# A change to a kernel

A Trainium2 kernel in raw Bass. Each change is traced through the code before it is run; then its result is given, and at the end why.

## The inputs

From the reference program:

~~~python
D_MODEL = 1024
BATCH = 1
SEQ = 256
DEPTH = 2
N_NSA_HEADS = 8
N_NSA_KV = 2
NSA_GROUP = N_NSA_HEADS // N_NSA_KV
N_SB_HEADS = 4
N_FOX_HEADS = 4
HEAD_DIM = D_MODEL // (N_NSA_HEADS + N_SB_HEADS + N_FOX_HEADS)
MIX_WIDTH = (N_NSA_HEADS + N_SB_HEADS + N_FOX_HEADS) * HEAD_DIM
ROPE_DIM = HEAD_DIM // 4
ROPE_THETA = 500000.0
CMP_BLOCK = 32
CMP_STRIDE = 16
CMP_HIDDEN = HEAD_DIM
SEL_BLOCK = 64
SEL_TOPK = 16
WINDOW = 512
Q_BLOCK = 128
SEL_Q_BLOCK = 32
MEM_LEN = 256
N_MEM_HEADS = 4
MEM_HEAD_DIM = 64
D_FF = 2816
CONV_WIDTH = 3
EPS = 1e-6
NSA_Q = N_NSA_HEADS * HEAD_DIM
NSA_KV = N_NSA_KV * HEAD_DIM
NSA_GATES = 3 * N_NSA_HEADS
SB_W = N_SB_HEADS * HEAD_DIM
FOX_W = N_FOX_HEADS * HEAD_DIM
IN_COLS = NSA_Q + 6 * NSA_KV + NSA_GATES + 3 * SB_W + 3 * FOX_W + N_FOX_HEADS
GRID_W = 64
CTX_LEN = 256
N_MIXERS = 2
RET_HEADS = 4
RET_QK_DIM = D_MODEL // RET_HEADS
RET_V_DIM = 2 * D_MODEL // RET_HEADS
RET_CHUNK = 128
DECAY_EXP_FWD = 5.0
DECAY_EXP_BWD = 5.5
def setup_inputs(seed=0):
    out = dict(first_inputs(seed))
    for name, value in second_inputs(seed + 1).items():
        if name != "x":
            out[name + "_2"] = value
    return out
def setup_inputs(seed=0):
    import zlib
    import numpy as np
    out = dict(_drawn_inputs(seed))
    spreads = {}
    factors = {'norm_mix': 3.144,
     'b_forget': 3.522,
     'cmp_pe_k': 8.0,
     'norm_cross': 8.0,
     'norm_mem': 8.0,
     'conv_b': 4.748,
     'norm_mix_2': 3.9,
     'norm_ffn_2': 6.535,
     'final_norm_2': 2.715}
    for name, (base, spread) in spreads.items():
        noise = np.random.default_rng([zlib.crc32(name.encode()), seed]).standard_normal(out[name].shape)
        drawn = base * np.exp(spread * noise) if base else spread * noise
        out[name] = __import__('jax').numpy.asarray(drawn.astype(out[name].dtype))
    for name, factor in factors.items():
        out[name] = (out[name] * factor).astype(out[name].dtype)
    return out
~~~

## The kernel

This version passes the check below. Parts that the changes do not touch are left out, as marked.

~~~python
import numpy as np
from contextlib import ExitStack
import concourse.bass as bass
from concourse import mybir
S = 256
D = 1024
KB = D // 128
DEPTH = 2
DH = 64
D_FF = 2816
FB = D_FF // 128
NC_BLK = 16
N_CMP = 15
CMP_L = 32
IN_COLS = 2844
EPS = 1e-6
NEG = -1e30
PIECE = 1024
# ... lines 19 to 46 stand in the diff
    return _v[0] - n
V_MIX = _take(2 * KB)
V_CROSS = _take(2 * KB)
V_MEM = _take(2 * KB)
V_FFN = _take(2 * KB)
V_CW = _take(DEPTH * 2 * FB * 3)
# ... lines 53 to 60 stand in the diff
V_CW2 = _take(3 * KB)
V_FINAL = _take(KB)
V_FINAL1 = _take(KB)
NV = _v[0]
_v[0] = 0
C_ID = _take(128)
C_ONES = _take(128)
# ... lines 68 to 76 left out
NCONST = _v[0]
def constants():
    c = np.zeros((128, NCONST), np.float32)
    p = np.arange(128)[:, None]
    f = np.arange(128)[None, :]
    c[:, C_ID:C_ID + 128] = p == f
    c[:, C_ONES:C_ONES + 128] = 1
    c[:, C_ROT:C_ROT + 128] = (-1.0 * ((f % 64 < 8) & (p == f + 8)) + 1.0 * ((f % 64 >= 8) & (f % 64 < 16) & (p == f - 8)))
    c[:, C_TRI:C_TRI + 128] = p <= f
    c[:, C_NTRI:C_NTRI + 128] = -1.0 * (p >= f)
    c[:, C_NONE:C_NONE + 128] = -1
    c[:, C_MQK:C_MQK + 128] = np.where(f > p, NEG, 0)
    c[:, C_MKQ:C_MKQ + 128] = np.where(p >= f, NEG, 0)
    for qt in range(2):
        n = np.arange(NC_BLK)[None, :]
        ok = (n < N_CMP) & (16 * n + CMP_L - 1 <= qt * 128 + p)
        c[:, C_CMP + qt * NC_BLK:C_CMP + (qt + 1) * NC_BLK] = np.where(ok, 0, NEG)
    for j in range(4):
        for g in range(2):
            c[:, C_BM + 2 * j + g] = (np.arange(128) // NC_BLK == g * 4 + j) & (np.arange(128) % NC_BLK < N_CMP)
    c[:, C_EPS] = EPS
    return c
def rope_first():
    inv = 500000.0 ** (-np.arange(8, dtype=np.float64) / 8)
    ang = inv[:, None] * np.arange(S)[None, :]
    cos, sin = np.ones((64, S)), np.zeros((64, S))
    cos[0:8], cos[8:16], sin[0:8], sin[8:16] = np.cos(ang), np.cos(ang), np.sin(ang), np.sin(ang)
    t = np.stack([np.concatenate([a, a]) for a in (cos, sin)], 1)
    return np.ascontiguousarray(t.astype(np.float32))
def rope_second():
    inv = 10000.0 ** (-np.arange(64, dtype=np.float64) / 64)
    t = np.arange(S)
    out = np.zeros((128, 4, S))
    for half, pos in enumerate((t // 64, t % 64)):
        ang = inv[:, None] * pos[None, :]
        out[:, half] = np.concatenate([np.cos(ang)] * 2)
        out[:, 2 + half] = np.concatenate([np.sin(ang)] * 2)
    p, f = np.arange(128)[:, None], np.arange(128)[None, :]
    rot = -1.0 * (p == f + 64) + 1.0 * (p == f - 64)
    return np.ascontiguousarray(np.concatenate([rot, out.reshape(128, -1)], 1).astype(np.float32))
def decays():
    out = np.zeros((RET_HEADS, 128, 4, S))
    i = np.arange(S)[None, :]
    j = np.arange(S)[:, None]
    for h in range(RET_HEADS):
        lf, lb = np.log1p(-2.0 ** (-5.0 - h)), np.log1p(-2.0 ** (-5.5 - h))
        own = np.where(i >= j, np.exp(np.maximum(i - j, 0) * lf), 0) + np.where(j >= i, np.exp(np.maximum(j - i, 0) * lb), 0)
        ctx = np.exp((i + 1.0 + S - 1 - j) * lf) + np.exp((S - i + j) * lb)
        out[h] = np.concatenate([own, ctx]).reshape(4, 128, S).transpose(1, 0, 2)
    return np.ascontiguousarray(out.astype(np.float32))
class Chain:
    def __init__(self, eng, sem):
        self.eng, self.sem, self.n, self.i, self.per = eng, sem, 0, None, 0
    def value(self):
        return self.n if self.i is None else self.i * self.per + self.n
    def link(self, ins):
        ins.then_inc(self.sem, 1)
        self.n += 1
        self.eng.wait_ge(self.sem, self.value())
    def enter(self, i, per):
        self.i, self.per, self.n_in = i, per, self.n
# ... lines 138 to 144 stand in the diff
    ctx = ExitStack()
    with ctx:
        def sb(name, shape, dt=F32):
            return ctx.enter_context(nc.sbuf_tensor(name, shape, dt))
        def sem(name):
            return ctx.enter_context(nc.semaphore(name))
        ring = sb("ring", [128, RING, PIECE])
# ... lines 152 to 160 left out
        vecs = sb("vecs", [128, NV])
        const = sb("const", [128, NCONST])
        identb = sb("identb", [128, 128], BF16)
        mqkb = sb("mqkb", [128, 128], BF16)
        mkqb = sb("mkqb", [128, 128], BF16)
        rope1 = sb("rope1", [128, 2, S])
        gw = sb("gw", [128, KB, 28])
        gwh = sb("gwh", [128, KB, 28], F32R)
        gwl = sb("gwl", [128, KB, 28], F32R)
        gates = sb("gates", [128, 2, 24])
        fu = sb("fu", [128, 2, 4])
# ... lines 172 to 174 left out
        CC = sb("CC", [128, S])
        w2bd = sb("w2bd", [128, 2, 128])
        hidk = sb("hidk", [128, NC_BLK])
        hidv = sb("hidv", [128, 8, NC_BLK])
        kcmp = sb("kcmp", [128, NC_BLK])
        VCb = sb("VCb", [128, 4, 128])
        cs = sb("cs", [128, 2, 8, NC_BLK])
        cmx = sb("cmx", [128, 2, 8])
        mq = sb("mq", [128, 2, S])
        mk = sb("mk", [128, 2, S])
        Vm = sb("Vm", [128, 4, 128])
        nmax = sb("nmax", [128, 2, 2])
        sums = sb("sums", [128, 2, 2])
        rinv = sb("rinv", [128, 2, 2])
# ... lines 189 to 196 stand in the diff
        arena_at = nc.sbuf_base
        sb("arena", [128, ARENA // 4])
        def at(name, shape, kb, dt=F32):
            return nc.alloc_sbuf_tensor_at(name, shape, dt, offset=arena_at + kb * 1024)
        P = at("P", [128, 22, S], 0)
        memT = at("memT", [128, KB, S], 0)
        Vt = at("Vt", [128, 12, 128], 22)
# ... lines 204 to 218 stand in the diff
        acc = [ctx.enter_context(nc.psum_tensor(f"acc{i}", [128, 512], F32)) for i in range(4)]
        proj = [ctx.enter_context(nc.psum_tensor(f"proj{i}", [128, 512], F32)) for i in range(2)]
        ob = [ctx.enter_context(nc.psum_tensor(f"ob{i}", [128, 512], F32)) for i in range(2)]
        misc = ob[1]
        ident = const[:, C_ID:C_ID + 128]
        ones = const[:, C_ONES:C_ONES + 128]
        eps = const[:, C_EPS:C_EPS + 1]
        in_x, in_mem, in_vec, in_const, in_ctx = (sem(n) for n in ("in_x", "in_mem", "in_vec", "in_const", "in_ctx"))
        in_rope1, in_rope2, in_gw, in_w1, in_w2 = (sem(n) for n in ("in_rope1", "in_rope2", "in_gw", "in_w1", "in_w2"))
        in_decay = [sem("in_decay0"), sem("in_decay1")]
        arrived = [sem(f"arrived{r}") for r in range(RING)]
        loaded = sem("loaded")
        consumed = sem("consumed")
        wh_ready = sem("wh_ready")
        mm_done = sem("mm_done")
# ... lines 234 to 238 left out
        setup_a, setup_v, setup_p = sem("setup_a"), sem("setup_v"), sem("setup_p")
        gwh_ready, gwl_ready, gate_mm, gates_ready, fa_ready, fl_ready, fw_ready, cc_mm, cc_ready = (
            sem(n) for n in ("gwh_ready", "gwl_ready", "gate_mm", "gates_ready", "fa_ready", "fl_ready", "fw_ready", "cc_mm", "cc_ready"))
        rope_mm, cos_done, rope_done = sem("rope_mm"), sem("cos_done"), sem("rope_done")
        turn_mm, turned = sem("turn_mm"), sem("turned")
        kb_ready, hid_mm, hid_ready, cmp_mm, kc_ready, vc_ready = (
            sem(n) for n in ("kb_ready", "hid_mm", "hid_ready", "cmp_mm", "kc_ready", "vc_ready"))
        cs_mm, cs_ready, ce_ready, pc_ready, pct_mm, pct_ready = (
            sem(n) for n in ("cs_mm", "cs_ready", "ce_ready", "pc_ready", "pct_mm", "pct_ready"))
        sc_ready, max_ready, exp_ready, p_ready, t_mm, pt_ready, pv_done = (
            sem(n) for n in ("sc_ready", "max_ready", "exp_ready", "p_ready", "t_mm", "pt_ready", "pv_done"))
        ln_ready, sp_ready, cut_ready = (sem(n) for n in ("ln_ready", "sp_ready", "cut_ready"))
# ... lines 251 to 258 stand in the diff
        block = ctx.enter_context(nc.Block())
        def units_first():
            out = []
            for j in range(4):
                for g in range(2):
                    for branch in (1, 2):
                        out.append(dict(kind="soft", b=j, g=g, q=P[64 * g:64 * g + 64, j, :],
                                        k=P[64 * g:64 * g + 64, 8 + branch, :], v=2 * (branch - 1),
                                        gate=(g * 4 + j) * 3 + branch, first=False))
# ... lines 268 to 277 left out
        def finish(units):
            for n, u in enumerate(units):
                u["ends"] = n + 1 == len(units) or units[n + 1]["b"] != u["b"]
                u["starts"] = n == 0 or units[n - 1]["b"] != u["b"]
# ... lines 282 to 287 stand in the diff
        VMEM = {"full": Vm}
        def loop(eng, steps, step, chain=None, per=0, peel=False):
            if peel:
# ... lines 291 to 329 left out
        def _(act):
            A = nc.scalar.activation
            chain = Chain(act, a_chain)
# ... lines 333 to 336 left out
            def weights(k, evac=None, per=0, peel=False, before=None, tail=None):
                st = TABLE[k]
                def step(i, last):
                    for s in range(2):
                        if last and s == 1 and tail:
                            tail()
                        act.wait_ge(mm_done, i * 2 + (st["p0"] + s + 1))
                        if before:
                            before(i, s)
                        if not last:
                            split(next_piece(st, i, s), s)
                        elif k + 1 < len(TABLE):
                            split(TABLE[k + 1]["r0"] + s, s)
                        if evac:
                            evac(i, s)
                loop(act, st["steps"], step, chain, per, peel)
                if evac:
                    n["q"] += st["steps"]
# ... lines 355 to 357 left out
            def copy_to(dst, scale=1.0):
                def evac(i, s):
# ... lines 360 to 372 left out
            def norm(src, shift=None, sel=0, final=False, squared=False, ahead=None, ahead_wait=None):
                m = n["norm"]
                if not squared:
                    for kb in range(KB):
                        square(src, m, kb)
                act.wait_ge(sq_used, 8 * m + 8)
                A(rms[:], misc[:, 0:S], ACT.Sqrt, bias=eps, scale=1.0 / D).then_inc(rms_ready, 1)
                n["norm"] += 1
                if final:
                    return
                m = n["split"]
                n["split"] += 1
                for kb in range(KB):
                    act.wait_ge(t_ready, 8 * m + kb + 1)
                    A(AH[:, kb, sel, :], scr2[:, kb % 4, :], ACT.Identity,
                      bias=0.0 if shift is None else shift[:, kb:kb + 1]).then_inc(nh_ready, 1)
                    if kb == 0 and ahead_wait:
                        ahead_wait()
                    if ahead is not None:
                        square(ahead, n["norm"], kb)
            def x_is(count):
                act.wait_ge(x_ready, count)
            def attend(units):
                u0, U = n["u"], len(units)
                def exps(v):
# ... lines 398 to 410 left out
                    for qt, (c, w) in enumerate(((0, 256), (256, 256)) if un["kind"] == "full" else ((0, 128), (128, 256))):
                        ins = A(scr1[:, 2 * (u % 2):2 * (u % 2) + 2, :].rearrange("p a n -> p (a n)")[:, c:c + w],
                                acc[u % 2][:, c:c + w], ACT.Exp, bias=nmax[:, u % 2, qt:qt + 1],
                                accum_out=sums[:, u % 2, qt:qt + 1])
# ... lines 415 to 441 left out
            A(identb[:], ident, ACT.Copy)
# ... lines 443 to 449 stand in the diff
                else:
                    act.wait_ge(in_x, 16)
                    split(0, 0)
                    split(1, 1)
            for i in range(DEPTH):
                k0 = i * len(FIRST)
                if i:
                    act.wait_ge(nl_ready, 8 * n["norm"])
                    act.dma_start(memT[:], memT_d).then_inc(in_mem, 16)
# ... lines 459 to 520 left out
                def up(step, s):
# ... lines 522 to 526 left out
                    cb = vecs[:, bass.ds(V_CB + i * 2 * FB + j, 1)]
# ... lines 528 to 530 left out
                    if s == 1:
                        act.wait_ge(bank_free[0], step + (n["q"] + 2))
                        A(cv[:, 0, :], cv[:, 0, :], ACT.Silu).then_inc(silu_ready, 1)
# ... lines 534 to 538 left out
                upper(FB - 1, n["pair"] + FB)
                n["pair"] += FB
                weights(k0 + 7, tail=squares(2) if i == DEPTH - 1 else None)
# ... lines 542 to 548 stand in the diff
                        A(cv[:, 0, :], proj[0][:, 0:S], ACT.Silu).then_inc(bank_free[0], 1)
# ... lines 550 to 552 left out
                act.preload_act_table(ACT.Silu)
                weights(k, swiglu)
                weights(k + 1, tail=squares(1))
# ... lines 556 to 567 stand in the diff
                A(G2[:, i * 2 + s, :], proj[s][:, 0:S], ACT.Silu).then_inc(bank_free[s], 1)
            act.preload_act_table(ACT.Silu)
            weights(K + 1, gate)
            def keys(i, s):
                A(K2[:, i * 2 + s, :], proj[s][:], ACT.Copy, scale=256 ** -0.5).then_inc(bank_free[s], 1)
            weights(K + 2, keys)
            def values(i, s):
                act.wait_ge(turn_mm, i * 2 + (4 * DEPTH + s - 1))
# ... lines 576 to 579 left out
            for h in range(RET_HEADS):
                if h + 1 < RET_HEADS:
                    if h:
                        act.wait_ge(ret_w, 2 * h)
                    act.dma_start(D2[:, (h + 1) % 2, :], decay_d[h + 1]).then_inc(in_decay[(h + 1) % 2], 16)
                o = ob if h % 2 == 0 else proj
                for b in range(2):
                    act.wait_ge(ret_o, h + 1)
                    A(scr2[:, 2 * b:2 * b + 2, :].rearrange("p a n -> p (a n)"), o[b][:], ACT.Square).then_inc(ret_sq, 1)
                act.wait_ge(ret_ms, h + 1)
                A(rms[:], acc[2][:, 0:S], ACT.Sqrt, bias=eps, scale=1.0 / 512).then_inc(ret_rms, 1)
                act.wait_ge(ret_t, h + 1)
                A(AH[:, 2 * h:2 * h + 2, :, :].rearrange("p a b n -> p (a b) n"), G2[:, 4 * h:4 * h + 4, :], ACT.Copy).then_inc(ret_h, 1)
# ... lines 593 to 599 stand in the diff
                    act.wait_ge(bank_free[1], i + (q + 1))
                    A(cv[:, 0, :], proj[0][:, 0:S], ACT.Copy).then_inc(bank_free[0], 1)
            weights(K + 7, conv_in)
            q2 = n["q"]
            act.wait_ge(bank_free[1], q2 + 1)
            def conv_gate(i, s):
                A(cv[:, s, :], CU[:, i * 2 + s, 1:S + 1], ACT.Copy,
                  scale=vecs[:, bass.ds(i * 2 + (V_CW2 + KB + s), 1)]).then_inc(tap_ready, 1)
# ... lines 608 to 616 left out
        def _(dve):
            V = nc.vector
            chain = Chain(dve, v_chain)
            n = dict(norm=0, split=0, q=0, u=0, soft=0, stick=0, o=0, tap=0, pair=0, gated=0, x=0, bank=0)
            def split(r, p, s):
                dve.wait_ge(wh_ready, p + 1)
                V.tensor_tensor(WL[:, s, :], ring[:, r % RING, :], WH[:, s, :].bitcast(F32), ALU.subtract).then_inc(consumed, 1)
# ... lines 624 to 636 stand in the diff
                    dve.wait_ge(bank_done, n["bank"])
                    if gate is None:
                        V.tensor_tensor(x[:, 2 * b:2 * b + 2, :], x[:, 2 * b:2 * b + 2, :],
                                        acc[b][:].rearrange("p (a n) -> p a n", a=2), ALU.add).then_inc(x_ready, 1)
                        n["x"] += 1
                        continue
                    for kb in (2 * b, 2 * b + 1):
                        V.scalar_tensor_tensor(out=x[:, kb, :], in0=acc[b][:, kb % 2 * S:kb % 2 * S + S], scalar=gate[:, kb:kb + 1],
# ... lines 645 to 655 stand in the diff
                    for s in range(2):
                        if last and s == 1 and into_x:
                            residual(gate)
                        if before:
                            dve.wait_ge(mm_done, i * 2 + (st["p0"] + s + 1))
                            before(i, s)
                        if not last:
                            split(next_piece(st, i, s), i * 2 + (st["p0"] + 2 + s), s)
                        elif k + 1 < len(TABLE):
                            split(TABLE[k + 1]["r0"] + s, TABLE[k + 1]["p0"] + s, s)
                        if evac:
                            if not before:
                                dve.wait_ge(mm_done, i * 2 + (st["p0"] + s + 1))
# ... lines 669 to 687 stand in the diff
                dve.wait_ge(fh_ready, count)
                V.tensor_tensor(FL[:, step, :], prod[:], FH[:, step, :].bitcast(F32), ALU.subtract).then_inc(fl2_ready, 1)
            def norm(src, gain, sel=0, shift=None, final=None):
# ... lines 691 to 718 left out
            def attend(units):
# ... lines 720 to 723 left out
                def first(v):
# ... lines 725 to 747 left out
                            ins = V.tensor_scalar(p, p, r, gates[:, qt, un["gate"]:un["gate"] + 1], ALU.mult, ALU.mult)
# ... lines 749 to 772 left out
            for i in range(DEPTH):
                k0 = i * len(FIRST)
# ... lines 775 to 779 left out
                    dve.wait_ge(in_x, 16)
# ... lines 781 to 791 stand in the diff
                chain.link(V.tensor_tensor(fu[:], misc[:, 0:56].rearrange("p (t c) -> p t c", t=2)[:, :, 24:28],
                                           vecs[:, V_BF + 4 * i:V_BF + 4 * i + 4].unsqueeze(1).to_broadcast([128, 2, 4]), ALU.add))
                V.scalar_tensor_tensor(out=fa[:], in0=fu[:], scalar=-1.0, in1=fu[:], op0=ALU.mult, op1=ALU.max).then_inc(fa_ready, 1)
                dve.wait_ge(fl_ready, i + 1)
                chain.link(V.scalar_tensor_tensor(out=fw[:, :, 32:36], in0=fu[:], scalar=0.0, in1=fl[:], op0=ALU.min, op1=ALU.subtract))
                V.tensor_scalar(fw[:, :, 0:4], fw[:, :, 32:36], -1.0, None, ALU.mult).then_inc(fw_ready, 1)
                for part, (b0, nb, banks) in enumerate(((0, 4, (0, 1)), (8, 3, (2, 3)))):
                    dve.wait_ge(rope_mm, 2 * i + part + 1)
                    for c, bank in enumerate(banks):
                        w = min(2, nb - 2 * c)
                        V.tensor_tensor(scr1[:, 2 * c:2 * c + w, :], acc[bank][:, 0:w * S].rearrange("p (a n) -> p a n", a=w),
                                        rope1[:, 1, :].unsqueeze(1).to_broadcast([128, w, S]), ALU.mult).then_inc(v_chain, 1)
                        chain.n += 1
                    dve.wait_ge(v_chain, chain.n)
# ... lines 806 to 811 stand in the diff
                                const[:, C_BM:C_BM + 8].rearrange("p (j g) -> p j g", g=2).unsqueeze(3).to_broadcast([128, 4, 2, 64]),
                                ALU.mult).then_inc(vc_ready, 1)
# ... lines 814 to 821 left out
                V.tensor_tensor(cs[:], cs[:], cmx[:].unsqueeze(3).to_broadcast([128, 2, 8, NC_BLK]), ALU.subtract).then_inc(cs_ready, 1)
                dve.wait_ge(ce_ready, i + 1)
                chain.link(V.tensor_reduce(cmx[:], cs[:], AX.X, ALU.add))
                chain.link(V.tensor_scalar(cmx[:], cmx[:], 1e-30, None, ALU.max))
                chain.link(V.reciprocal(cmx[:], cmx[:]))
# ... lines 827 to 833 stand in the diff
                attend(units_memory())
                weights(k0 + 5, into_x=True)
                norm(x, vecs[:, V_FFN + i * KB:V_FFN + (i + 1) * KB])
                def up(step, s):
# ... lines 838 to 844 left out
                    if s == 1:
# ... lines 846 to 849 left out
                        V.tensor_tensor(prod[:], cv[:, 0, :], cv[:, 1, :], ALU.mult).then_inc(prod_ready, 1)
# ... lines 851 to 854 left out
                dve.wait_ge(prod_ready, n["pair"] + FB)
                lower(FB - 1, n["gated"] + FB)
# ... lines 857 to 879 stand in the diff
                    if s == 0:
# ... lines 881 to 883 left out
                    V.tensor_tensor(prod[:], cv[:, 0, :], proj[1][:, 0:S], ALU.mult).then_inc(bank_free[1], 1)
                def swiglu(step, s):
                    if s == 1:
# ... lines 887 to 896 stand in the diff
            n["q"] += 4 + 8 + 4
            st = TABLE[K + 3]
            def turned_out(i, s, m):
                dve.wait_ge(turn_mm, m)
                V.tensor_copy(V2[:, :, bass.ds(i * 256 + s * 128, 128)], acc[s][:].rearrange("p (a n) -> p a n", a=4)).then_inc(turned_v, 1)
# ... lines 902 to 937 left out
            for h in range(RET_HEADS):
# ... lines 939 to 945 left out
                dve.wait_ge(ret_rms, h + 1)
                chain.link(V.reciprocal(rstd[:], rms[:]))
                g4 = G2[:, 4 * h:4 * h + 4, :]
                V.tensor_tensor(g4, g4, rstd[:].unsqueeze(1).to_broadcast([128, 4, S]), ALU.mult).then_inc(ret_t, 1)
                dve.wait_ge(ret_h, h + 1)
                hi = AH[:, 2 * h:2 * h + 2, :, :].rearrange("p a b n -> p (a b) n")
# ... lines 952 to 960 stand in the diff
                    dve.wait_ge(bank_free[0], i + (q + 2))
                    V.tensor_tensor(CU[:, i, 1:S + 1], cv[:, 0, :], proj[1][:, 0:S], ALU.mult).then_inc(bank_free[1], 1)
            dve.wait_ge(setup_p, 2 + DEPTH)
            weights(K + 7, conv_in)
            dve.wait_ge(bank_free[1], n["q"] + 1)
            def conv_gate(i, s):
# ... lines 967 to 971 left out
                V.tensor_tensor(prod[:], cv[:, s, :], proj[s][:, 0:S], ALU.mult).then_inc(bank_free[s], 1)
            def conv_lower(i, s):
                dve.wait_ge(fh_ready, i * 2 + (n["gated"] + s + 1))
                V.tensor_tensor(FL[:, i * 2 + s, :], prod[:], FH[:, i * 2 + s, :].bitcast(F32), ALU.subtract).then_inc(fl2_ready, 1)
# ... lines 976 to 982 stand in the diff
        def _(pool):
            G = nc.gpsimd
            G.memset(w2bd[:], 0.0).then_inc(p_chain, 1)
            pool.wait_ge(p_chain, 1)
            pool.sem_inc(setup_p, 1)
            links = 1
# ... lines 989 to 999 stand in the diff
                    pe0 = V_PE + (2 * i + which) * CMP_L
                    G.memset(out[:, :, N_CMP:NC_BLK], 0.0).then_inc(p_chain, 1)
                    for half in range(2):
                        G.tensor_tensor(out[:, 16 * half:16 * half + 16, 0:N_CMP], rows[:, :, half:half + N_CMP],
                                        vecs[:, pe0 + 16 * half:pe0 + 16 * half + 16].unsqueeze(2).to_broadcast([128, 16, N_CMP]),
                                        ALU.add).then_inc(p_chain, 1)
                    pool.wait_ge(p_chain, links + 3)
                    pool.sem_inc(kb_ready, 1)
# ... lines 1008 to 1018 left out
                for v, un in enumerate(units_first()):
                    if un["kind"] == "stick":
# ... lines 1021 to 1024 left out
                        G.affine_select(out=d, in_=d, pattern=[[0, 2], [1, 128]], compare_op=ALU.is_gt, fill=0.0,
                                        base=0, channel_multiplier=-1).then_inc(cut_ready, 1)
# ... lines 1027 to 1041 left out
        def _(pe):
            T = nc.tensor
            n = dict(norm=0, split=0, q=0, u=0, soft=0, o=0, bank=0)
            def mm(out, lhsT, rhs, start, stop):
                return T.matmul(out, lhsT, rhs, start=start, stop=stop, skip_group_check=True)
# ... lines 1047 to 1050 left out
            def norm(split=True):
                m = n["norm"]
                n["split"] += split
                for kb in range(KB):
                    pe.wait_ge(sq_ready, 8 * m + kb + 1)
                    mm(misc[:, 0:S], ones, scr1[:, kb % 4, :], kb == 0, kb == KB - 1).then_inc(sq_used, 1)
                n["norm"] += 1
            def make(k, hi, lo, w=S, fresh=False):
# ... lines 1059 to 1072 left out
                def first_step():
# ... lines 1074 to 1083 left out
                    for s in range(2):
                        pe.wait_ge(consumed, piece_place(st, 0, s) + 1)
# ... lines 1086 to 1092 stand in the diff
                    step(0)
                if st["steps"] > alone:
# ... lines 1095 to 1097 left out
            def add(k, hi, lo, after_first=None):
# ... lines 1099 to 1225 left out
            for i in range(DEPTH):
                k0 = i * len(FIRST)
# ... lines 1228 to 1307 left out
                pe.wait_ge(ol_ready, n["o"])
                add(k0 + 5, lambda s0, s: AH[:, s0 * 2 + s, 0, :], lambda s0, s: AL[:, s0 * 2 + s, 0, :])
# ... lines 1310 to 1322 stand in the diff
                make(k, X(AH), X(AL), fresh=True)
                add_gated(k + 1, gated - FB, FB)
# ... lines 1325 to 1424 left out
    kb, nb = w.shape[0] // 128, w.shape[1] // 128
# ... lines 1426 to 1432 left out
def layout(inp):
# ... lines 1434 to 1440 left out
    pieces = {}
    for i in range(DEPTH):
# ... lines 1443 to 1448 left out
        pieces["mq", i] = outputs_first(a["w_mq"][i])
        pieces["mo", i] = inputs_first(a["w_mo"][i])
# ... lines 1451 to 1457 stand in the diff
    pieces["rq", 0], pieces["rk", 0], pieces["rv", 0], pieces["rg", 0] = r[0:8], r[8:16], r[16:32], r[32:48]
    pieces["ro", 0] = inputs_first(a["ret_w_o_2"][0])
    c = outputs_first(a["conv_w_in_2"][0])
    pieces["cx", 1] = np.stack([c[8:16], c[16:24]], 1).reshape(16, 128, PIECE)
# ... lines 1462 to 1483 stand in the diff
    v[:, V_BF:V_BF + 8] = a["b_forget"].reshape(1, -1)
    for i in range(DEPTH):
        for which, name in ((0, "cmp_pe_k"), (1, "cmp_pe_v")):
            at = V_PE + (2 * i + which) * CMP_L
# ... lines 1488 to 1491 left out
    gw = np.stack([np.concatenate([a["w_in"][i][:, 1280:1304], a["w_in"][i][:, f0:]], 1).reshape(KB, 128, 28).transpose(1, 0, 2)
                   for i in range(DEPTH)])
# ... lines 1494 to 1500 stand in the diff
    from concourse.bass_utils import run_bass_kernel_spmd
# ... lines 1502 to 1509 left out
~~~

## The check

Each version is built for the chip and then run in the instruction-level simulator with its race detector on. The run must end, and the outputs must be finite and agree with the reference within bounds. A version can fail by a data race, a semaphore race, a deadlock, NaN or inf, wrong values, a read of memory that it has not written, or a refusal by the build. The simulator fills memory that was never written with NaN and refuses most reads of bytes that still belong to an earlier tile.

## Change 1, to the kernel above

~~~diff
--- before.py
+++ after.py
@@ -19,28 +19,34 @@
 RING = 8
 LAG = 5
 RET_HEADS = 4
-FIRST = [("q", 8, 2), ("kv", 14, 2), ("mkv", 4, 0), ("out", 8, 1), ("mq", 2, 0), ("mo", 2, 0),
-         ("up", 2 * FB, 0), ("down", FB, 2)]
-STAGES = [(name, i, n, ada) for i in range(DEPTH) for name, n, ada in FIRST]
-STAGES += [("rq", 0, 8, 0), ("rg", 0, 16, 0), ("rk", 0, 8, 0), ("rv", 0, 16, 0), ("ro", 0, 16, 0),
-           ("f13", 0, 2 * FB, 0), ("f2", 0, FB, 0),
-           ("cx", 1, 16, 0), ("cb", 1, 8, 0), ("co", 1, 8, 0), ("f13", 1, 2 * FB, 0), ("f2", 1, FB, 0)]
+FIRST = ["q", "kv", "mkv", "out", "mq", "mo", "up", "down"]
+STAGES = [("q", 0, 8, 0, 0), ("kv", 0, 14, 0, 0), ("mkv", 0, 4, 0, 0), ("out", 0, 8, 0, 14), ("mq", 0, 2, 0, 0), ("mo", 0, 2, 0, 0),
+          ("up", 0, 2 * FB, 0, 0), ("down", 0, FB, 2, 0),
+          ("q", 1, 8, 0, 0), ("kv", 1, 14, 0, 0), ("mkv", 1, 4, 0, 0), ("out", 1, 8, 0, 12), ("mq", 1, 2, 0, 0), ("mo", 1, 2, 0, 0),
+          ("up", 1, 2 * FB, 0, 0), ("down", 1, FB, 0, 0),
+          ("rq", 0, 8, 2, 0), ("rg", 0, 16, 2, 0), ("rk", 0, 8, 2, 0), ("rv", 0, 16, 0, 0), ("ro", 0, 16, 2, 0),
+          ("f13", 0, 2 * FB, 0, 0), ("f2", 0, FB, 0, 0),
+          ("cx", 1, 16, 0, 0), ("cb", 1, 8, 0, 0), ("co", 1, 8, 0, 0), ("f13", 1, 2 * FB, 0, 0), ("f2", 1, FB, 0, 0)]
+N_MOD = 48
 def stage_table():
-    table, r, p = [], 0, 0
-    for name, i, n, ada in STAGES:
-        table.append(dict(name=name, layer=i, n=n, ada=ada, steps=n // 2, r0=r, p0=p, per=2 + ada))
-        r += n // 2 * (2 + ada)
+    table, r, p, j = [], 0, 0, 0
+    for name, i, n, ada, pre in STAGES:
+        table.append(dict(name=name, layer=i, n=n, ada=ada, pre=pre, steps=n // 2, r0=r, base=r + 2 + pre, p0=p, per=2 + ada,
+                          j_pre=j, j_step=j + pre))
+        r += n // 2 * (2 + ada) + pre
+        j += n // 2 * ada + pre
         p += n
+    assert j == DEPTH * N_MOD
     return table, r
 TABLE, N_STREAM = stage_table()
 def next_piece(st, i, s):
-    return i * st["per"] + (st["r0"] + 2 + s * (st["per"] // 2))
+    return i * st["per"] + (st["base"] + s * (st["per"] // 2))
 def piece_place(st, i, s):
     if type(i) is int and i == 0:
         return st["r0"] + s
-    return i * st["per"] + (st["r0"] + 2 - st["per"] + s * (st["per"] // 2))
+    return i * st["per"] + (st["base"] - st["per"] + s * (st["per"] // 2))
 def ada_place(st, i, a, last):
-    return i * st["per"] + (st["r0"] + 2 + (a if last else (a + 2 - st["ada"]) * (st["per"] // 2) + 1))
+    return i * st["per"] + (st["base"] + (a if last else (a + 2 - st["ada"]) * (st["per"] // 2) + 1))
 _v = [0]
 def _take(n):
     _v[0] += n
@@ -53,8 +59,6 @@
 V_CB = _take(DEPTH * 2 * FB)
 V_BF = _take(DEPTH * 4)
 V_PE = _take(DEPTH * 2 * CMP_L)
-V_C = _take(KB)
-V_CC = _take(KB)
 V_ADAB = _take(2 * 48)
 V_MIX2 = _take(2 * KB)
 V_FFN2 = _take(2 * KB)
@@ -138,7 +142,7 @@
     def leave(self, steps):
         assert self.n - self.n_in == self.per, (self.n - self.n_in, self.per)
         self.i, self.n = None, self.n_in + self.per * steps
-def transformer(nc, xT_d, memT_d, ctxT_d, stream_d, vecs_d, const_d, rope1_d, rope2_d, decay_d,
+def transformer(nc, xT_d, memT_d, ctxT_d, cond_d, stream_d, vecs_d, const_d, rope1_d, rope2_d, decay_d,
                 gw_d, w1_d, w2_d, out_d):
     F32, F32R, BF16 = mybir.dt.float32, mybir.dt.float32r, mybir.dt.bfloat16
     ALU, ACT, AX = mybir.AluOpType, mybir.ActivationFunctionType, mybir.AxisListType
@@ -189,8 +193,9 @@
         cv = sb("cv", [128, 2, S])
         prod = sb("prod", [128, S])
         PcT = prod
-        csilu = sb("csilu", [128, 2 * KB])
-        mod = sb("mod", [128, DEPTH, 48])
+        crow = sb("crow", [128, 2, PIECE])
+        junk = sb("junk", [128, PIECE])
+        mod = sb("mod", [128, DEPTH * 48])
         modc = sb("modc", [128, 2 * KB])
         gs = sb("gs", [128, 5, KB])
         ARENA = 80 * 1024
@@ -204,15 +209,13 @@
         W1 = at("W1", [128, CMP_L, 128], 28)
         FH = at("FH", [128, FB, S], 0, F32R)
         FL = at("FL", [128, FB, S], 22, F32R)
-        ada = at("ada", [128, 6, PIECE], 48)
-        adac = at("adac", [128, 2, PIECE], 72)
         Q2 = at("Q2", [128, 8, S], 0)
         G2 = at("G2", [128, 16, S], 8)
         K2 = at("K2", [128, 8, 2 * S], 24)
         V2 = at("V2", [128, 4, 2048], 40)
         D2 = at("D2", [128, 2, 4 * S], 72)
         rope2 = at("rope2", [128, 128 + 4 * S], 72)
-        ctxT = at("ctxT", [128, KB, S], 40)
+        ctxT = at("ctxT", [128, KB, S], 48)
         CU = at("CU", [128, KB, S + 2], 48)
         ybuf = at("ybuf", [128, KB, S], 48)
         og = ybuf
@@ -251,8 +254,8 @@
         oh_ready, ol_ready = sem("oh_ready"), sem("ol_ready")
         tap_ready, silu_ready, prod_ready, fh_ready, fl2_ready = (
             sem(n) for n in ("tap_ready", "silu_ready", "prod_ready", "fh_ready", "fl2_ready"))
-        ada_ready, mod_mm, mod_ready, ret_sc, ret_w, ret_o, ret_sq, ret_ms, ret_rms, ret_t, ret_h, ret_l = (
-            sem(n) for n in ("ada_ready", "mod_mm", "mod_ready", "ret_sc", "ret_w", "ret_o", "ret_sq", "ret_ms", "ret_rms", "ret_t", "ret_h", "ret_l"))
+        in_cond, mod_ready, ret_sc, ret_w, ret_o, ret_sq, ret_ms, ret_rms, ret_t, ret_h, ret_l = (
+            sem(n) for n in ("in_cond", "mod_ready", "ret_sc", "ret_w", "ret_o", "ret_sq", "ret_ms", "ret_rms", "ret_t", "ret_h", "ret_l"))
         y_ready, out_done, turned_v = sem("y_ready"), sem("out_done"), sem("turned_v")
         half_mm, in_w1_half = sem("half_mm"), sem("in_w1_half")
         bank_done = sem("bank_done")
@@ -282,6 +285,8 @@
             return units
         def count(units, kinds):
             return sum(u["kind"] in kinds for u in units)
+        def mod_of(layer, c):
+            return mod[:, 48 * layer + KB * c:48 * layer + KB * c + KB]
         def is_first(step):
             return type(step) is int and step == 0
         SOFT = ("soft", "fox", "full")
@@ -443,7 +448,10 @@
             A(mqkb[:], const[:, C_MQK:C_MQK + 128], ACT.Copy)
             A(mkqb[:], const[:, C_MKQ:C_MKQ + 128], ACT.Copy)
             act.wait_ge(in_vec, 16)
-            A(csilu[:], vecs[:, V_C:V_C + 2 * KB], ACT.Silu).then_inc(setup_a, 1)
+            act.dma_start(crow[:], cond_d.unsqueeze(0).to_broadcast([128, 2, PIECE])).then_inc(in_cond, 16)
+            act.dma_start(ctxT[:], ctxT_d).then_inc(in_ctx, 16)
+            act.wait_ge(in_cond, 16)
+            A(crow[:], crow[:], ACT.Silu).then_inc(setup_a, 1)
             def x_there():
                 if n["x"]:
                     x_is(n["x"])
@@ -542,7 +550,7 @@
                 n["x"] += 4
             K = DEPTH * len(FIRST)
             def second_ffn(k, layer, first):
-                norm(x, shift=mod[:, layer, 24:32], squared=True)
+                norm(x, shift=mod_of(layer, 3), squared=True)
                 q = n["q"] + 1
                 def swiglu(step, s):
                     if s == 0:
@@ -556,12 +564,12 @@
                 n["x"] += 8
             norm(x, squared=True, final=True)
             n["x"] += 8
-            act.wait_ge(mod_ready, 2)
-            act.dma_start(ctxT[:], ctxT_d).then_inc(in_ctx, 16)
+            act.wait_ge(mm_done, TABLE[K]["p0"])
             act.dma_start(rope2[:], rope2_d).then_inc(in_rope2, 16)
             x_is(n["x"])
             act.wait_ge(in_ctx, 16)
-            norm(x, shift=mod[:, 0, 0:8], ahead=ctxT)
+            act.wait_ge(mod_ready, 1)
+            norm(x, shift=mod_of(0, 0), ahead=ctxT)
             norm(ctxT, shift=modc[:, 0:8], sel=1, squared=True)
             weights(K, copy_to(lambda j: Q2[:, j, :]))
             def gate(i, s):
@@ -593,7 +601,8 @@
             weights(K + 4, tail=squares(1))
             n["x"] += 8
             second_ffn(K + 5, 0, True)
-            norm(x, shift=mod[:, 1, 0:8], squared=True)
+            act.wait_ge(mod_ready, 2)
+            norm(x, shift=mod_of(1, 0), squared=True)
             q = n["q"]
             def conv_in(i, s):
                 if s == 0:
@@ -624,13 +633,17 @@
             def ada_piece(r, j, ctx_too, last):
                 dve.wait_ge(loaded, r + 1)
                 dve.wait_ge(consumed, r if last else r - 1)
-                g, kb = j // KB, j % KB
-                ins = V.scalar_tensor_tensor(out=ada[:, g, :], in0=ring[:, r % RING, :], scalar=csilu[:, bass.ds(kb, 1)],
-                                             in1=ada[:, g, :], op0=ALU.mult, op1=ALU.add)
+                ins = V.scalar_tensor_tensor(out=junk[:], in0=ring[:, r % RING, :], scalar=1.0, in1=crow[:, 0, :],
+                                             op0=ALU.mult, op1=ALU.mult, accum_out=mod[:, bass.ds(j, 1)])
                 if ctx_too:
-                    ins = V.scalar_tensor_tensor(out=adac[:, g, :], in0=ring[:, r % RING, :], scalar=csilu[:, bass.ds(kb + KB, 1)],
-                                                 in1=adac[:, g, :], op0=ALU.mult, op1=ALU.add)
+                    chain.link(ins)
+                    ins = V.scalar_tensor_tensor(out=junk[:], in0=ring[:, r % RING, :], scalar=1.0, in1=crow[:, 1, :],
+                                                 op0=ALU.mult, op1=ALU.mult, accum_out=modc[:, bass.ds(j, 1)])
                 ins.then_inc(consumed, 1)
+            def ada_ahead(k):
+                st = TABLE[k]
+                for a in range(st["pre"]):
+                    ada_piece(st["r0"] + 2 + a, st["j_pre"] + a, st["j_pre"] + a < 16, True)
             def residual(gate):
                 for b in range(4):
                     n["bank"] += 1
@@ -645,11 +658,11 @@
                                                in1=x[:, kb, :], op0=ALU.mult, op1=ALU.add).then_inc(x_ready, 1)
                     n["x"] += 2
                 dve.wait_ge(x_ready, n["x"])
-            def weights(k, evac=None, per=0, j0=0, ctx_to=0, peel=False, before=None, gate=None, into_x=False):
+            def weights(k, evac=None, per=0, peel=False, before=None, gate=None, into_x=False):
                 st = TABLE[k]
-                def part(i, last, both):
+                def part(i, last):
                     def ada(a):
-                        ada_piece(ada_place(st, i, a, last), i * st["ada"] + (j0 + a), both, last)
+                        ada_piece(ada_place(st, i, a, last), i * st["ada"] + (st["j_step"] + a), False, last)
                     if last:
                         for a in range(st["ada"]):
                             ada(a)
@@ -669,19 +682,18 @@
                             evac(i, s)
                         if not last and s >= 2 - st["ada"]:
                             ada(s - (2 - st["ada"]))
-                both = min(max(ctx_to - j0, 0) // max(st["ada"], 1), st["steps"] - 1)
                 if peel:
-                    part(0, False, both > 0)
-                for a, b, flag in ((1 if peel else 0, both, True), (max(both, 1 if peel else 0), st["steps"] - 1, False)):
-                    if b > a:
-                        with dve.Fori(a, b) as i:
-                            chain.enter(i, per)
-                            chain.n -= a * per
-                            chain.n_in -= a * per
-                            part(i, False, flag)
-                        chain.i = None
-                        chain.n = chain.n_in + per * b
-                part(st["steps"] - 1, True, j0 + st["steps"] * st["ada"] <= ctx_to)
+                    part(0, False)
+                first = 1 if peel else 0
+                if st["steps"] - 1 > first:
+                    with dve.Fori(first, st["steps"] - 1) as i:
+                        chain.enter(i, per)
+                        chain.n -= first * per
+                        chain.n_in -= first * per
+                        part(i, False)
+                    chain.i = None
+                    chain.n = chain.n_in + per * (st["steps"] - 1)
+                part(st["steps"] - 1, True)
                 if evac:
                     n["q"] += st["steps"]
             def lower(step, count):
@@ -781,11 +793,8 @@
                 norm(x, vecs[:, V_MIX + i * KB:V_MIX + (i + 1) * KB])
                 dve.wait_ge(gwh_ready, i + 1)
                 V.tensor_tensor(gwl[:], gw[:], gwh[:].bitcast(F32), ALU.subtract).then_inc(gwl_ready, 1)
-                dve.wait_ge(ada_ready, 2 * (i + 1))
-                dve.wait_ge(setup_a, 1)
-                both = 16 if i == 0 else 0
-                weights(k0, j0=0, ctx_to=both)
-                weights(k0 + 1, j0=8, ctx_to=both)
+                weights(k0)
+                weights(k0 + 1)
                 weights(k0 + 2)
                 n["q"] += 4 + 7 + 2
                 dve.wait_ge(gates_ready, i + 1)
@@ -806,6 +815,8 @@
                     dve.wait_ge(cos_done, 2 * i + part + 1)
                     V.tensor_tensor(P[:, b0:b0 + nb, :], P[:, b0:b0 + nb, :], scr1[:, 0:nb, :], ALU.add).then_inc(rope_done, 1)
                     dve.wait_ge(rope_done, 2 * i + part + 1)
+                dve.wait_ge(setup_a, 1)
+                ada_ahead(k0 + 3)
                 dve.wait_ge(cmp_mm, 2 * i + 1)
                 V.tensor_tensor(VCb[:].rearrange("p j (g e) -> p j g e", g=2),
                                 ob[0][:, 0:128].rearrange("p (g e) -> p g e", g=2).unsqueeze(1).to_broadcast([128, 4, 2, 64]),
@@ -827,7 +838,7 @@
                 chain.link(V.tensor_tensor(cmx[:], cmx[:], gates[:].rearrange("p t (h b) -> p t h b", b=3)[:, :, :, 0], ALU.mult))
                 V.tensor_tensor(cs[:], cs[:], cmx[:].unsqueeze(3).to_broadcast([128, 2, 8, NC_BLK]), ALU.mult).then_inc(pc_ready, 1)
                 attend(units_first())
-                weights(k0 + 3, j0=22, into_x=True)
+                weights(k0 + 3, into_x=True)
                 norm(x, vecs[:, V_CROSS + i * KB:V_CROSS + (i + 1) * KB])
                 weights(k0 + 4)
                 n["q"] += 1
@@ -857,23 +868,25 @@
                 n["tap"] += 2 * FB
                 n["pair"] += FB
                 n["gated"] += FB
-                weights(k0 + 7, j0=26, into_x=True)
-                dve.wait_ge(mod_mm, i + 1)
-                ins = V.tensor_tensor(mod[:, i, :], ob[0][:, 0:48], vecs[:, V_ADAB + 48 * i:V_ADAB + 48 * (i + 1)], ALU.add)
-                if i == 0:
-                    ins = V.tensor_tensor(modc[:], ob[0][:, 48:64], vecs[:, V_ADAB:V_ADAB + 16], ALU.add)
-                chain.link(ins)
-                dve.sem_inc(mod_ready, 1)
+                weights(k0 + 7, into_x=True)
             K = DEPTH * len(FIRST)
             norm(x, vecs[:, V_FINAL1:V_FINAL1 + KB], final=(x, x_ready))
             n["x"] += KB
             dve.wait_ge(x_ready, n["x"])
-            for c, (scale, gain) in enumerate(((mod[:, 0, 8:16], V_MIX2), (modc[:, 8:16], V_MIX2), (mod[:, 0, 32:40], V_FFN2),
-                                               (mod[:, 1, 8:16], V_MIX2 + KB), (mod[:, 1, 32:40], V_FFN2 + KB))):
-                chain.link(V.scalar_tensor_tensor(out=gs[:, c, :], in0=scale, scalar=1.0, in1=vecs[:, gain:gain + KB],
-                                                  op0=ALU.add, op1=ALU.mult))
+            chain.link(V.tensor_tensor(modc[:], modc[:], vecs[:, V_ADAB:V_ADAB + 16], ALU.add))
+            def modulations(layer):
+                whole = mod[:, 48 * layer:48 * layer + 48]
+                chain.link(V.tensor_tensor(whole, whole, vecs[:, V_ADAB + 48 * layer:V_ADAB + 48 * layer + 48], ALU.add))
+                dve.sem_inc(mod_ready, 1)
+                scales = [(2 * layer, mod_of(layer, 1), V_MIX2 + KB * layer), (2 * layer + 1, mod_of(layer, 4), V_FFN2 + KB * layer)]
+                if layer == 0:
+                    scales.append((4, modc[:, 8:16], V_MIX2))
+                for c, scale, gain in scales:
+                    chain.link(V.scalar_tensor_tensor(out=gs[:, c, :], in0=scale, scalar=1.0, in1=vecs[:, gain:gain + KB],
+                                                      op0=ALU.add, op1=ALU.mult))
+            modulations(0)
             def second_ffn(k, layer):
-                norm(x, gs[:, 2 + 2 * layer, :], shift=mod[:, layer, 24:32])
+                norm(x, gs[:, 1 + 2 * layer, :], shift=mod_of(layer, 3))
                 q = n["q"] + 1
                 gated = n["gated"]
                 def product(step, s):
@@ -887,10 +900,10 @@
                         lower(step, step + (gated + 1))
                 weights(k, swiglu, before=product)
                 n["gated"] += FB
-                weights(k + 1, gate=mod[:, layer, 40:48], into_x=True)
-            norm(x, gs[:, 0, :], shift=mod[:, 0, 0:8])
+                weights(k + 1, gate=mod_of(layer, 5), into_x=True)
+            norm(x, gs[:, 0, :], shift=mod_of(0, 0))
             dve.wait_ge(in_ctx, 16)
-            norm(ctxT, gs[:, 1, :], sel=1, shift=modc[:, 0:8])
+            norm(ctxT, gs[:, 4, :], sel=1, shift=modc[:, 0:8])
             weights(K)
             weights(K + 1)
             weights(K + 2)
@@ -952,9 +965,10 @@
                 V.tensor_tensor(AL[:, 2 * h:2 * h + 2, :, :].rearrange("p a b n -> p (a b) n"), g4, hi.bitcast(F32),
                                 ALU.subtract).then_inc(ret_l, 1)
             dve.wait_ge(ret_l, RET_HEADS)
-            weights(K + 4, gate=mod[:, 0, 16:24], into_x=True)
+            weights(K + 4, gate=mod_of(0, 2), into_x=True)
             second_ffn(K + 5, 0)
-            norm(x, gs[:, 3, :], shift=mod[:, 1, 0:8])
+            modulations(1)
+            norm(x, gs[:, 2, :], shift=mod_of(1, 0))
             q = n["q"]
             def conv_in(i, s):
                 if s == 1:
@@ -976,7 +990,7 @@
                 dve.wait_ge(fl2_ready, i * 2 + (n["gated"] + s + 1))
             weights(K + 8, conv_lower, per=4, before=conv_gate)
             n["gated"] += 8
-            weights(K + 9, gate=mod[:, 1, 16:24], into_x=True)
+            weights(K + 9, gate=mod_of(1, 2), into_x=True)
             second_ffn(K + 10, 1)
             norm(x, vecs[:, V_FINAL:V_FINAL + KB], final=(ybuf, y_ready))
         @block.gpsimd
@@ -989,11 +1003,8 @@
             stick = 0
             for i in range(DEPTH):
                 if i:
-                    pool.wait_ge(mod_ready, i)
                     pool.wait_ge(mm_done, TABLE[i * len(FIRST)]["p0"])
                 G.memset(W1[:], 0.0).then_inc(setup_p, 1)
-                G.memset(ada[:], 0.0).then_inc(ada_ready, 1)
-                G.memset(adac[:], 0.0).then_inc(ada_ready, 1)
                 def compressed_rows(links, which, blk, dst):
                     rows = P[:, blk, :].rearrange("p (n r) -> p r n", r=16)
                     out = dst.rearrange("p a n -> p (a n)").rearrange("p (l n) -> p l n", n=NC_BLK)
@@ -1086,7 +1097,7 @@
                         for kb in range(KB):
                             ins = mm(proj[s][:, 0:w], lower(s, kb), hi(kb), False, kb == KB - 1)
                         ins.then_inc(mm_done, 1)
-                alone = 1 if st["ada"] or fresh else 0
+                alone = 1 if st["ada"] or st["pre"] or fresh else 0
                 if fresh:
                     first_step()
                 elif alone:
@@ -1310,13 +1321,6 @@
                 norm()
                 make(k0 + 6, X(AH), X(AL), fresh=True)
                 add_gated(k0 + 7, FB * i, FB)
-                pe.wait_ge(consumed, TABLE[k0 + 8]["r0"])
-                for b in range(48):
-                    ins = mm(ob[0][:, b:b + 1], ada[:, b // 8, 128 * (b % 8):128 * (b % 8) + 128], ones[:, 0:1], True, True)
-                if i == 0:
-                    for b in range(16):
-                        ins = mm(ob[0][:, 48 + b:49 + b], adac[:, b // 8, 128 * (b % 8):128 * (b % 8) + 128], ones[:, 0:1], True, True)
-                ins.then_inc(mod_mm, 1)
             K = DEPTH * len(FIRST)
             def second_ffn(k, gated):
                 norm()
@@ -1451,7 +1455,7 @@
         up = outputs_first(a["w_up"][i])
         pieces["up", i] = np.stack([up[:FB], up[FB:]], 1).reshape(2 * FB, 128, PIECE)
         pieces["down", i] = inputs_first(a["w_down"][i])
-        pieces["ada", i] = a["ada_w_2"][i].reshape(KB, 128, 6, PIECE).transpose(2, 0, 1, 3).reshape(48, 128, PIECE)
+        pieces["ada", i] = a["ada_w_2"][i].T.reshape(N_MOD, 128, PIECE)
         pieces["f13", i] = np.stack([outputs_first(a["ffn_w1_2"][i]), outputs_first(a["ffn_w3_2"][i])], 1).reshape(2 * FB, 128, PIECE)
         pieces["f2", i] = inputs_first(a["ffn_w2_2"][i])
     r = outputs_first(a["ret_w_qkvg_2"][0])
@@ -1462,22 +1466,22 @@
     pieces["cb", 1] = c[0:8]
     pieces["co", 1] = inputs_first(a["conv_w_out_2"][0])
     stream = np.empty((N_STREAM, 128, PIECE), np.float32)
-    ada_at = [0, 0]
-    for at, (name, i, n, ada) in enumerate(STAGES):
+    ada = np.concatenate([pieces["ada", i] for i in range(DEPTH)])
+    for at, (name, i, n, per_step, pre) in enumerate(STAGES):
         assert len(pieces[name, i]) == n, (name, len(pieces[name, i]), n)
         st, w = TABLE[at], pieces[name, i]
         stream[st["r0"]], stream[st["r0"] + 1] = w[0], w[1]
+        for k in range(pre):
+            stream[st["r0"] + 2 + k] = ada[st["j_pre"] + k]
         for step in range(st["steps"]):
             last = step == st["steps"] - 1
             for half in range(0 if last else 2):
                 stream[next_piece(st, step, half)] = w[2 * step + 2 + half]
-            for k in range(ada):
-                stream[ada_place(st, step, k, last)] = pieces["ada", i][ada_at[i]]
-                ada_at[i] += 1
-    assert ada_at == [48, 48]
+            for k in range(per_step):
+                stream[ada_place(st, step, k, last)] = ada[st["j_step"] + step * per_step + k]
     v = np.empty((128, NV), np.float32)
     for at, name in ((V_MIX, "norm_mix"), (V_CROSS, "norm_cross"), (V_MEM, "norm_mem"), (V_FFN, "norm_ffn"),
-                     (V_CW, "conv_w"), (V_CB, "conv_b"), (V_C, "c_2"), (V_CC, "c_ctx_2"), (V_ADAB, "ada_b_2"),
+                     (V_CW, "conv_w"), (V_CB, "conv_b"), (V_ADAB, "ada_b_2"),
                      (V_MIX2, "norm_mix_2"), (V_FFN2, "norm_ffn_2"), (V_CW2, "conv_w_2")):
         t = columns(a[name].reshape(-1))
         v[:, at:at + t.shape[1]] = t
@@ -1494,7 +1498,7 @@
     w1 = np.stack([np.stack([a[n_][i].transpose(1, 0, 2) for n_ in ("cmp_wk1", "cmp_wv1")]) for i in range(DEPTH)])
     w2 = np.stack([np.stack([a[n_][i] for n_ in ("cmp_wk2", "cmp_wv2")]) for i in range(DEPTH)])
     return dict(xT=features_first(a["x"][0]), memT=features_first(a["mem"][0]), ctxT=features_first(a["ctx_2"][0]),
-                stream=stream, vecs=v, const=constants(), rope1=rope_first(), rope2=rope_second(), decay=decays().reshape(RET_HEADS, 128, 4 * S),
+                cond=np.ascontiguousarray(np.stack([a["c_2"][0], a["c_ctx_2"]])), stream=stream, vecs=v, const=constants(), rope1=rope_first(), rope2=rope_second(), decay=decays().reshape(RET_HEADS, 128, 4 * S),
                 gw=np.ascontiguousarray(gw), w1=np.ascontiguousarray(w1), w2=np.ascontiguousarray(w2))
 def kernel(**inputs):
     import concourse.bacc as bacc
~~~

### Trace

1. The diff, hunk by hunk.
 - Stage list: `FIRST` becomes names; `STAGES` gains `pre`; the table gains `base`, `j_pre`, `j_step`.
 - `vecs`: `V_C` and `V_CC` go. A new input `cond_d` appears.
 - SBUF: `csilu` becomes `crow` [128,2,1024], `junk` [128,1024] is added, `mod` is flattened to 96 columns. `ada` and `adac` leave the arena, and `ctxT` moves from 40 to 48 KiB.
 - Semaphores: `ada_ready` and `mod_mm` go, `in_cond` comes.
 - ScalarE: loads `crow` and `ctxT` at the start, applies Silu, and has new waits before the second model's norms.
 - VectorE: `ada_piece` becomes a dot product with `accum_out`; `ada_ahead`, a single loop in `weights`, and `modulations` are new.
 - GpSimd: two memsets and the `mod_ready` wait go.
 - TensorE: `alone` looks at `pre`; the matmuls into `ob[0]` for `mod` go.
 - Host: ada pieces are transposed and the stream is packed by `j`.

2. Does the table add up? Ada pieces are counted as `n // 2 * ada + pre`: out 0 gives 14, down 0 gives 11*2 = 22, out 1 gives 12, rq 8, rg 16, rk 8, ro 16. The sum is 96 = 2*48, so `assert j == DEPTH * N_MOD` holds. Layer 0 takes 14 + 22 + 12 = 48, complete at out 1. Layer 1 takes 8 + 16 + 8 + 16 = 48, complete at ro, before `modulations(1)`.

3. Do stream places collide? For out 0, the two first pieces are r0 and r0+1, pre pieces are r0+2 to r0+15, and base is r0+16. Steps 0 to 2 put halves at r0+16/17, 18/19, 20/21, so the stage ends at r0+22, and the table adds 4*2 + 14 = 22. For down 0 (per 4), step 0 has halves at base and base+2, with ada at base+1 and base+3. The last step, i = 10, has ada at base+40 and 41, hence r0+43, and the stage holds 11*4 = 44. Both close exactly.

4. Is the new arithmetic the right one? `a["ada_w_2"][i].T.reshape(N_MOD, 128, PIECE)` puts output 128j+p in row p of piece j. The row multiplied by `crow[:, 0, :]` and summed is output 128j+p, stored at `mod[p, j]`. `mod_of(layer, c)` takes columns 48*layer + 8c to +8, which matches. `V_ADAB` uses the same 48 columns per layer.

5. Could a ring wait on `consumed` hang with 14 pre pieces in eight slots? In `ada_ahead` each piece uses `last=True`: wait `loaded >= r+1` and `consumed >= r`. At a=0, r = r0+2, and the two first out pieces were split at the end of `weights(k0 + 2)` (`TABLE[k + 1]["r0"] + s`), so `consumed` reaches r0+2. Each later piece waits for its predecessor, which VectorE has already issued. Nothing in these trips waits for TensorE's out stage. The loader's lines are left out; the printed waits show no cycle.

6. Is `junk` overwritten while another accumulation is in flight? In a middle down step, the ada piece at base+4i+1 waits `consumed >= r-1`, so piece r-2, the previous ada of the run, has completed. In the last step the wait is r. With `ctx_too`, `chain.link(ins)` waits between the two instructions. The `junk` writes are ordered.

7. Who fills `crow`? ScalarE issues the DMA with `in_cond`, waits 16, applies Silu in place, and increments `setup_a`. VectorE waits `setup_a` 1 just before `ada_ahead(k0 + 3)`, and down 0 comes later. The Trainium skill's DMA page says only the full 16 means all data landed; that is the value waited for. This closes.

8. Does the early load of `ctxT` hit live bytes? It occupies 48 to 56 KiB. In the first model P ends at 22, Vt at 28, W1 at 44 and FL at 44, while `ada`, which began at 48, is gone. Later `V2` (40 to 72) covers it, but `V2` is written from rv's turned values, after ctxT has been normed. `rope2` at 72 lies above every remaining first-model buffer. Both are free.

9. Are removed waits still covered? GpSimd's memset of W1 (28 to 44) overlaps FL of layer 0; the remaining wait `mm_done` at `TABLE[8]["p0"]` stands for all layer-0 matmuls. ScalarE now waits `mm_done` at `TABLE[K]["p0"]` before rope2, then `mod_ready` 1 before `mod_of(0, 0)`. `modulations` increments `mod_ready` after its linked add, so 1 and 2 correspond to layers 0 and 1. No waiter of `ada_ready` or `mod_mm` remains in the printed lines.

10. Do consumers outside the first model fit the new ada counts? rq, rg, rk go through `make`, where `alone` handles a nonlinear first place. ro goes through code partly left out (`add`), so its first-step treatment cannot be read.

11. Space: `crow` 8192 bytes plus `junk` 4096 bytes are new, with `csilu` and 16 columns of `vecs` removed. Allocations are left out, so the total cannot be formed.

12. Who writes all sixteen columns of `modc`? Its only printed column write is `accum_out=modc[:, bass.ds(j, 1)]` under `if ctx_too`. In `ada_ahead`, `ctx_too` is `st["j_pre"] + a < 16`.
 - Out 0: `j_pre` = 0 and a = 0 to 13, so columns 0 to 13 are written.
 - Out 1: `j_pre` = 14 + 22 = 36, so the flag is False.
 - Step pieces: `ada_piece(ada_place(...), i * st["ada"] + (st["j_step"] + a), False, last)` always passes False.
 Down 0 has `j_step` = 14, so its step i=0 handles j = 14 and j = 15 for `mod` only. Columns 14 and 15 of `modc` are skipped. The earlier code had a `both` loop bound for this; the new one does not.

13. Is there another writer of these two columns? The old full write, `V.tensor_tensor(modc[:], ob[0][:, 48:64], ...)`, is deleted, and no memset of `modc` is printed. `modc` is its own `sb` allocation of 16 columns, not an arena alias, so no other tensor leaves values there.

14. What reads them? `chain.link(V.tensor_tensor(modc[:], modc[:], vecs[:, V_ADAB:V_ADAB + 16], ALU.add))` reads all 16 columns. Never-written bytes hold NaN, and columns 14 and 15 are never written before this read. Then `scales.append((4, modc[:, 8:16], V_MIX2))` makes `gs[:, 4, 6]` and `gs[:, 4, 7]` depend on them. `norm(ctxT, gs[:, 4, :], sel=1, ...)` uses these for blocks 6 and 7 of the context rows. These feed K2 and V2 through matmuls.

15. Weighing. The unwritten context modulations for j = 14 and 15 are certain on every schedule and arise after the first model. Steps 2 to 9 show no earlier race or hang; space and `add` remain unseen but less likely. The root is a read of two unwritten columns. The forecast is NaN met on the way, with an uninitialised-read report as the near alternative.

Verdict before the run: it produces NaN or inf (chance of passing: 4 in 100).

### Result

The version was refused by the build.

~~~text
AssertionError: ran out of SBUF while allocating tensor arena (dt.float32[128, 20480]); need 81920B, have 70464B (base=158880, top=229344)
  line 1510, in kernel: transformer(nc, *args, out)
  line 203, in transformer: sb("arena", [128, ARENA // 4])
  line 152, in sb: return ctx.enter_context(nc.sbuf_tensor(name, shape, dt))
~~~

## Trying a fix

The build gave `arena` base 158880 and end 229344: 70464 bytes for its 81920, 11456 short. The change's `crow` and `junk` take 8192 + 4096 = 12288 bytes outside the arena. Without them 82752 bytes remain. Both move here, and the arena is free for them from 56 to 72 KiB until `values` fills `V2` at 40 to 72. `crow` at 60 and `junk` at 68 fit until then. The ada pieces of `ro` come after `V2`, so `rk` and `ro` give up their 24. `down` 1 takes 22 and `out` 0 two more: 16 + 22 + 12 + 22 + 8 + 16 = 96, with layer 0 complete in `out` 1. The 16 leading pieces of `out` 0 also write `modc` columns 14 and 15, the gap of step 12.

~~~diff
--- before.py
+++ after.py
@@ -21,9 +21,9 @@
 RET_HEADS = 4
 FIRST = ["q", "kv", "mkv", "out", "mq", "mo", "up", "down"]
-STAGES = [("q", 0, 8, 0, 0), ("kv", 0, 14, 0, 0), ("mkv", 0, 4, 0, 0), ("out", 0, 8, 0, 14), ("mq", 0, 2, 0, 0), ("mo", 0, 2, 0, 0),
+STAGES = [("q", 0, 8, 0, 0), ("kv", 0, 14, 0, 0), ("mkv", 0, 4, 0, 0), ("out", 0, 8, 0, 16), ("mq", 0, 2, 0, 0), ("mo", 0, 2, 0, 0),
           ("up", 0, 2 * FB, 0, 0), ("down", 0, FB, 2, 0),
           ("q", 1, 8, 0, 0), ("kv", 1, 14, 0, 0), ("mkv", 1, 4, 0, 0), ("out", 1, 8, 0, 12), ("mq", 1, 2, 0, 0), ("mo", 1, 2, 0, 0),
-          ("up", 1, 2 * FB, 0, 0), ("down", 1, FB, 0, 0),
-          ("rq", 0, 8, 2, 0), ("rg", 0, 16, 2, 0), ("rk", 0, 8, 2, 0), ("rv", 0, 16, 0, 0), ("ro", 0, 16, 2, 0),
+          ("up", 1, 2 * FB, 0, 0), ("down", 1, FB, 2, 0),
+          ("rq", 0, 8, 2, 0), ("rg", 0, 16, 2, 0), ("rk", 0, 8, 0, 0), ("rv", 0, 16, 0, 0), ("ro", 0, 16, 0, 0),
           ("f13", 0, 2 * FB, 0, 0), ("f2", 0, FB, 0, 0),
           ("cx", 1, 16, 0, 0), ("cb", 1, 8, 0, 0), ("co", 1, 8, 0, 0), ("f13", 1, 2 * FB, 0, 0), ("f2", 1, FB, 0, 0)]
@@ -194,6 +194,4 @@
         prod = sb("prod", [128, S])
         PcT = prod
-        crow = sb("crow", [128, 2, PIECE])
-        junk = sb("junk", [128, PIECE])
         mod = sb("mod", [128, DEPTH * 48])
         modc = sb("modc", [128, 2 * KB])
@@ -217,4 +215,6 @@
         rope2 = at("rope2", [128, 128 + 4 * S], 72)
         ctxT = at("ctxT", [128, KB, S], 48)
+        crow = at("crow", [128, 2, PIECE], 60)
+        junk = at("junk", [128, PIECE], 68)
         CU = at("CU", [128, KB, S + 2], 48)
         ybuf = at("ybuf", [128, KB, S], 48)
~~~

The arena gets 82752 bytes for 81920. `crow` and `junk` meet no printed arena tensor before `V2`, whose writes follow matmuls that likely wait for later `consumed` counts. The stream keeps 96 ada pieces, and all `modc` columns are written. The risks are left-out lines: the loader with 16 leading pieces, the first step in `add` with `pre`, and a clash over `crow` the detector might see. These leave the outcome moderately likely to pass. Chance of passing: 66 in 100.

The patched version passed the check.

The run confirms that the allocations fit and that the check passes with the new piece schedule; the patched version was not run on a chip. It tested the hunks together, so none is proven alone, and the order of reads of `crow` before writes to `V2` rested on left-out waits. The place of `V2` is a reason for `ro` alone: `rk` comes before `rv`, whose results fill `V2`, and giving up its 8 pieces only makes the sum 96 once `down` 1 takes 22. The printed write to `V2` stands in `turned_out`, not `values`. The patch cures the fault and gives up ada work beside `rk` and `ro`.

## Why change 1 failed

An arena of fixed size returns nothing when views inside it go: `at(...)` placed `ada` and `adac` there, and `ARENA = 80 * 1024` stays. Net growth is 12160 bytes, because `csilu` and 16 columns of `vecs` return 64 each. Before the change the same sum left 704 bytes to spare. The build's message decides; its top is 32 bytes below the 224 KiB that the Trainium skill's SBUF page calls active, of which roughly 208 KiB is called usable.

On a chip. The build refuses this version, so no program exists and nothing reaches a chip.

The trace in hindsight. Step 11 stopped at "Allocations are left out, so the total cannot be formed." The total cannot be formed exactly, but the growth can: 12160 bytes against an unchanged arena, although step 1 had listed `ada` and `adac` as arena buffers. A growth of nearly 12 KiB with an unknown margin needed weight.

Steps 12 to 14 found a fault visible in the code: `modc` columns 14 and 15 have no writer before the bias add. It was not run, because the build stopped first. The patched version does not have it: its first out stage has `pre` 16, so `ctx_too` holds for all sixteen columns. Step 15 ranked that fault first and called space "less likely" without weighing the growth.

To carry over. When a change replaces views inside a fixed arena by new `sb` buffers, count the new bytes as pure growth, since the arena keeps its size. Where the allocations are not all printed, weigh that growth against an unknown margin before setting space aside.
